# A change to a kernel

A Trainium2 kernel in raw Bass. Each change is traced through the code before it is run; then its result is given, and at the end why.

## The inputs

From the reference program:

~~~python
D_MODEL = 1024
BATCH = 1
SEQ = 512
DEPTH = 2
CHUNK = 64
N_EVEN = (DEPTH + 1) // 2
N_ODD = DEPTH // 2
LRU_WIDTH = 512
LRU_BLOCKS = 8
LRU_BLOCK = LRU_WIDTH // LRU_BLOCKS
LRU_CONV = 4
LRU_C = 8.0
SB_HEADS = 8
SB_HEAD_DIM = 64
SB_WIDTH = SB_HEADS * SB_HEAD_DIM
SB_QBLOCK = 128
EVEN_IN = 2 * LRU_WIDTH + 3 * SB_WIDTH
EVEN_MIX = LRU_WIDTH + SB_WIDTH
SW_HEADS = 16
SW_KV_HEADS = 4
SW_GROUPS = SW_HEADS // SW_KV_HEADS
SW_HEAD_DIM = 64
SW_WINDOW = 128
SW_WINDOW_CHUNKS = SW_WINDOW // CHUNK
ODD_IN = (SW_HEADS + 2 * SW_KV_HEADS) * SW_HEAD_DIM
ROPE_THETA = 10000.0
D_FF = 2816
FFN_CONV = 3
RMS_EPS = 1e-6
kernel_name = "hybrid_rglru_stickbreak_swa_convffn"
~~~

The reference program's inputs, by name, type and shape:

~~~text
x: float32 [1, 512, 1024]
positions: int32 [1, 512]
even_w_in: float32 [1, 1024, 2560]
even_conv_w: float32 [1, 4, 512]
even_conv_b: float32 [1, 512]
lru_w_a: float32 [1, 8, 64, 64]
lru_b_a: float32 [1, 8, 64]
lru_w_x: float32 [1, 8, 64, 64]
lru_b_x: float32 [1, 8, 64]
lru_lambda: float32 [1, 512]
even_w_out: float32 [1, 1024, 1024]
odd_w_qkv: float32 [1, 1024, 1536]
odd_sinks: float32 [1, 16]
odd_w_o: float32 [1, 1024, 1024]
ffn_w_up: float32 [2, 1024, 5632]
ffn_conv_w: float32 [2, 3, 5632]
ffn_conv_b: float32 [2, 5632]
ffn_w_down: float32 [2, 2816, 1024]
norm_mix_pre: float32 [2, 1024]
norm_mix_post: float32 [2, 1024]
norm_ffn_pre: float32 [2, 1024]
norm_ffn_post: float32 [2, 1024]
~~~

## The kernel

This version passes the check below. Parts that the changes do not touch are left out, as marked.

~~~python
from contextlib import ExitStack
import numpy as np
import concourse.bass as bass
from concourse import mybir
F32 = mybir.dt.float32
F32R = mybir.dt.float32r
BF16 = mybir.dt.bfloat16
I32 = mybir.dt.int32
ALU = mybir.AluOpType
ACT = mybir.ActivationFunctionType
AX = mybir.AxisListType
P = 128
T = 512
D = 1024
DT = D // P
TT = T // P
# ... lines 17 to 29 left out
UK = 8
# ... lines 31 to 33 left out
N_IN, N_OUT, N_UP, N_DOWN, N_QKV = 10, 4, FT, 4 * len(DOWN_K), 6
U_IN = 0
U_OUT = [N_IN, 0]
U_UP = [U_OUT[0] + N_OUT, 0]
U_DOWN = [U_UP[0] + N_UP, 0]
U_QKV = U_DOWN[0] + N_DOWN
U_OUT[1] = U_QKV + N_QKV
U_UP[1] = U_OUT[1] + N_OUT
U_DOWN[1] = U_UP[1] + N_UP
N_UNITS = U_DOWN[1] + N_DOWN
# ... lines 44 to 50 left out
def group_of(u):
    shift = 0
    for layer in range(2):
        if u >= U_DOWN[layer] + N_DOWN:
            shift += G_SHIFT
        elif u >= U_DOWN[layer]:
            return U_DOWN[layer] - shift + (u - U_DOWN[layer]) // len(DOWN_K)
# ... lines 58 to 66 left out
SHIFTED = {2, 7, U_UP[0] + 1, U_QKV, U_QKV + 1, U_QKV + 2, U_UP[1] + 1, *(U_DOWN[0] + 9 + c for c in range(3))}
# ... lines 68 to 76 left out
def pre_sums(p):
    return (DT - 1) * p
# ... lines 79 to 93 left out
    return 16 * sum(slot(v) == slot(u) for v in range(2, u + 1))
def build(nc, io, out):
    es = ExitStack()
    def sem(name):
        return es.enter_context(nc.semaphore(name))
    base = (nc.sbuf_base + 31) // 32 * 32
    where = [base]
    def at(name, shape, dt, offset):
        return nc.alloc_sbuf_tensor_at(name, shape, dt, offset=offset)
    def size(shape, dt):
        n = 2 if dt == BF16 else 4
        for s in shape[1:]:
            n *= s
        return (n + 31) // 32 * 32
    def begin_at(r):
        where[0] += (r - where[0]) % 512
    def place(name, shape, dt):
        t = at(name, shape, dt, where[0])
        where[0] += size(shape, dt)
        return t
    w_raw, w_lo, w_hi = [], [], []
    for s in range(RING):
        w_lo.append(at(f"w_lo{s}", [P, UK, 2, P], F32R, where[0]))
# ... lines 117 to 122 stand in the diff
    hx_hi = place("hx_hi", [P, DT, T], F32R)
    hx_lo_f32 = at("hx_lo_f32", [P, DT, T], F32, where[0])
    hx_lo = place("hx_lo", [P, DT, T], F32R)
    const = place("const", [P, 2 * P + 2], F32)
    ident, ones = (const[:, P * i:P * i + P] for i in range(2))
    inv_freq, rope_sign = const[:, 2 * P:2 * P + 1], const[:, 2 * P + 1:2 * P + 2]
    nearest = place("nearest", [P, T], F32)
    vec = place("vec", [P, V_ROWS0 + 2 * V_ROWSF], F32)
    nlam = place("nlam", [P, LT], F32)
    plam = place("plam", [P, LT], F32)
    narrow = place("narrow", [P, 10, 8], F32)
    std = place("std", [P, TT], F32)
    rcol = place("rcol", [P, TT], F32)
    sink = place("sink", [P, 8], F32)
    nsink = place("nsink", [P, 8], F32)
    sink_row = place("sink_row", [P, 16], F32)
    rbc = place("rbc", [P, T], F32)
    tables_at = where[0]
    cos_t = place("cos_t", [P, T], F32)
    sin_t = place("sin_t", [P, T], F32)
    sumsq_at = where[0]
    sumsq = place("sumsq", [P, T], F32)
    tmp0 = where[0]
# ... lines 146 to 150 left out
    g0 = where[0]
    big0 = g0 + 320
    g_hi = place("g_hi", [P, FT, T], F32R)
    g_lo = place("g_lo", [P, FT, T], F32R)
    where[0] += big0 - g0
    assert where[0] <= nc.sbuf_usable_end, (where[0], nc.sbuf_usable_end)
    sq = [at(f"sq{b}", [P, T], F32, tmp0 + (0, 2, 3)[b] * T * 4) for b in range(3)]
    diag = at("diag", [P, TT, P], F32, tmp0 + T * 4)
    class big:
        at_ = big0
    def inbig(name, shape, dt):
        t = at(name, shape, dt, big.at_)
        big.at_ += size(shape, dt)
        assert big.at_ <= where[0], name
        return t
    SPAN = sum(T - P * j for j in range(TT))
    ROWS_AT = {3: 0, 2: T, 0: 2 * T - P, 1: 2 * T}
    KEYS_AT = {j: ROWS_AT[TT - 1 - j] for j in range(TT)}
    yb_hi = inbig("yb_hi", [P, LT, T], F32R)
    yb_lo = inbig("yb_lo", [P, LT, T], F32R)
    v0 = inbig("v0", [P, TT, LRU], F32)
    q_at = big.at_
    qT = inbig("qT", [P, LT, T], F32)
    K_AT = [big.at_, sumsq_at, tmp0 + 2 * T * 4, tmp0 + 3 * T * 4]
    kT = [inbig("kT0", [P, T], F32), sumsq] + [at(f"kT{2 + i}", [P, T], F32, tmp0 + (2 + i) * T * 4) for i in range(2)]
    sig = [inbig(f"sig{e}", [P, 2 * SPAN], F32) for e in range(2)]
    keep, taken = ([t[:, SPAN * i:SPAN * i + SPAN] for t in sig] for i in range(2))
    w_keys = keep
    warm = at("warm", [P, HALF], F32, big0)
    lru0 = big.at_
    xc = inbig("xc", [P, LT, T], F32)
    ya_hi = at("ya_hi", [P, LT, T], F32R, big.at_)
    lru_a = at("lru_a", [P, LT, T], F32, big.at_)
    lru_r = inbig("lru_r", [P, LT, T], F32)
    ya_lo = at("ya_lo", [P, LT, T], F32R, big.at_)
    lru_i = inbig("lru_i", [P, LT, T], F32)
    gr = at("gr", [P, LT, T], F32, big.at_)
    xc_sw = at("xc_sw", [P, LT, T], F32, big.at_)
    lru_th = inbig("lru_th", [P, LT, T], F32)
    pos_i = at("pos_i", [P, T], I32, big.at_)
    assert big.at_ + T * 4 <= nc.sbuf_usable_end
# ... lines 192 to 201 stand in the diff
        shifted.append((at(f"w_lo_s{s}", [P, UK, 2, P], F32R, a), at(f"w_raw_s{s}", [P, UK, 2, P], F32, a),
                        at(f"w_hi_s{s}", [P, UK, 2, P], F32R, a + UK * 2 * P * 4)))
    for slots, t in ((w_lo, hx_lo), (w_raw, hx_lo_f32)):
        for u in (U_LAST_OUT, U_OUT_END):
            assert OWN_SLOT.index(u) == len(slots) - RING
            slots.append(t[:, :, HALF:T].rearrange("p k (b n) -> p k b n", b=2))
    big.at_ = big0
    y_hi = inbig("y_hi", [P, DT, T], F32R)
    y_lo = inbig("y_lo", [P, DT, T], F32R)
    mix0 = big.at_
    big.at_ = mix0
    qr = inbig("qr", [P, KV, NCH, 2, CHUNK], F32)
    kk = at("kk", [P, KV, T], F32, tmp0)
    assert tmp0 + KV * T * 4 <= big0
    v1 = inbig("v1", [P, TT, KV * HD], F32)
    v1s = inbig("v1s", [P, TT, KV * HD], F32)
    rp, rsw = [], []
    for i in range(2):
        if i:
            w_hi.append(at("w_hi_o", [P, UK, 2, P], F32R, big.at_))
        rp.append([inbig(f"rp{i}{b}", [P, T], F32) for b in range(2)])
        rsw.append([inbig(f"rsw{i}{b}", [P, T], F32) for b in range(2)])
    w_hi.append(at("w_hi_e", [P, UK, 2, P], F32R, q_at))
    for lo, raw, hi in shifted:
        w_lo.append(lo)
        w_raw.append(raw)
        w_hi.append(hi)
# ... lines 229 to 235 stand in the diff
        return ps[:, T * b:T * (b + n)]
    OUT0_BANKS = [6, 0, 4, 2]
    def wide(w):
        return w[:].rearrange("p (k a) b n -> p k (a b n)", a=2)
    def wide_bank(half, t):
        g = group_of(U_DOWN[1])
        if half == 0:
            return bank((group_banks(g), group_banks(g) + 1, 6, 7)[t])
        return bank((group_banks(g + 2), group_banks(g + 2) + 1, turn_bank(0), turn_bank(1))[t])
    def turn_bank(i):
        return group_banks(group_of(U_DOWN[1]) + 1) + i % 2
    def tokens_of(h):
        return slice(HALF * h, HALF * h + HALF)
    def halves(t):
        return t.rearrange("p (h c) -> p h c", h=2)
    def out_tile(u, b0, b):
        if u in HALVED:
            return bank(b0, 2).rearrange("p (h b c) -> p b h c", h=2, b=2)[:, b]
        return halves(bank(b0 + b))
    def group_banks(g):
        if g == G_QKV + N_QKV - 1:
            return 0
# ... lines 258 to 264 left out
    S_BANKS, T_BANK, O_BANK = 4, 6, 7
# ... lines 266 to 272 left out
    warm_ready = sem("warm_ready")
    const_in, nearest_in, vec_in, pos_in, gates_in, sink_in = (sem(n) for n in (
        "const_in", "nearest_in", "vec_in", "pos_in", "gates_in", "sink_in"))
    x_loaded = [sem(f"x_loaded{i}") for i in range(DT)]
    first_in = [sem(f"first_in{n}") for n in range(10)]
    first_hi, first_lo, pregain_in = sem("first_hi"), sem("first_lo"), sem("pregain_in")
    w_loaded = [sem(f"w_loaded{s}") for s in range(RING + len(OWN_SLOT))]
    up_first = sem("up_first")
    w_hi_done, w_lo_done, unit_done, group_evac = (sem(n) for n in (
        "w_hi_done", "w_lo_done", "unit_done", "group_evac"))
    half_mm, half_evac = sem("half_mm"), sem("half_evac")
    hx_hi_done, hx_ready, post_t, x_new, m_first = (sem(n) for n in (
        "hx_hi_done", "hx_ready", "post_t", "x_new", "m_first"))
    sq_done, sum_done, ms_mm, std_done, rcol_done, diag_done, bc_mm, rbc_done = (sem(n) for n in (
        "sq_done", "sum_done", "ms_mm", "std_done", "rcol_done", "diag_done", "bc_mm", "rbc_done"))
    psq_done, psum_done, pms_mm, pstd_done, prcol_done, pdiag_done, pbc_mm = (sem(n) for n in (
        "psq_done", "psum_done", "pms_mm", "pstd_done", "prcol_done", "pdiag_done", "pbc_mm"))
    ahalf_mm, ahalf_evac = sem("ahalf_mm"), sem("ahalf_evac")
    psq_last = sem("psq_last")
    setup_v, setup_a = sem("setup_v"), sem("setup_a")
    xc_swapped = sem("xc_swapped")
    xc_center, xc_tap, gate_mm, gate_act, lru_act, lru_dve = (sem(n) for n in (
        "xc_center", "xc_tap", "gate_mm", "gate_act", "lru_act", "lru_dve"))
    y_hi_done, y_ready = sem("y_hi_done"), sem("y_ready")
    ya_hi_done, ya_ready, yb_hi_done, yb_ready = (sem(n) for n in ("ya_hi_done", "ya_ready", "yb_hi_done", "yb_ready"))
    z_mm, sig_done, left_done, w_done, w_turned, w_copied, av_mm, lru_sq = (sem(n) for n in (
        "z_mm", "sig_done", "left_done", "w_done", "w_turned", "w_copied", "av_mm", "lru_sq"))
    scaled, center, tapped, gelu_done, prod_done, g_hi_done, g_ready = (sem(n) for n in (
        "scaled", "center", "tapped", "gelu_done", "prod_done", "g_hi_done", "g_ready"))
    rope_sw = [[sem(f"rope_swapped{i}{b}") for b in range(2)] for i in range(2)]
    rope_raw, rope_tables, rope_cos, rope_mul, rope_done, v_shift, v_raw = (sem(n) for n in (
        "rope_raw", "rope_tables", "rope_cos", "rope_mul", "rope_done", "v_shift", "v_raw"))
# ... lines 305 to 312 stand in the diff
    def ffn_vec(layer, what, j):
        return FFN_TAPS + V_ROWSF * layer + 2 * FT * what + j
    def gain(which, layer, i):
        c = 16 * which + 8 * layer + i
        return vec[:, c:c + 1]
    def col(c):
        return vec[:, bass.ds(c, 1)] if not isinstance(c, int) else vec[:, c:c + 1]
    def tile_(t, i):
        return t[:, bass.ds(i, 1), :].rearrange("p a t -> p (a t)") if not isinstance(i, int) else t[:, i, :]
    def sw_kw(s, c):
        return HD if s % 2 == 0 and c == 0 else P
    def by_head(t):
        return t.rearrange("p (h c) -> p h c", h=2)
    def y_tokens(t, s):
        kv, hf = s // 2, s % 2
        return t[:, 2 * kv:2 * kv + 2, HALF * hf:HALF * hf + HALF].rearrange("p g (c t) -> p g c t", t=CHUNK)
    def values_out():
        return bank(O_BANK).rearrange("p (c g t) -> p g c t", c=4, g=2)
    def split_at(layer, u):
        return {0: u + 4, 1: None, 2: None}.get(u - U_UP[layer], u + 2)
    block = es.enter_context(nc.Block())
    FIRST_K = [(0, 1), (1, 2), (2, 4), (4, 6), (6, 8)]
    LAST_PIECE = 2 * len(FIRST_K) - 2
# ... lines 336 to 344 left out
    def load_piece(engine, n):
        u, ks = first_piece(n)
        engine.dma_start(w_raw[u][:, ks].rearrange("p k b n -> p k (b n)"), io["even_w_in"][4 + 2 * u][:, ks]).then_inc(first_in[n], 16)
    @block.sync
    def _(sp_):
        def slot_free(u, i=None, per=0):
            if i is not None:
                sp_.wait_ge(unit_done, i * per + (u - RING + 1))
            elif slot_before(u) >= 0:
                sp_.wait_ge(unit_done, slot_before(u) + 1)
        def load(u, src, dst=None):
            sp_.dma_start(w_raw[buffer(u)][:] if dst is None else dst, src).then_inc(w_loaded[slot(u)], 16)
        def cols(w, c0):
            return w[c0 // (2 * P)]
        def whole(s, k=UK):
            return w_raw[s][:, 0:k].rearrange("p k b n -> p k (b n)")
# ... lines 361 to 365 left out
        def load_x(i):
            sp_.dma_start(x[:, i, :], io["x_t"][P * i:P * i + P, :]).then_inc(x_loaded[i], 16)
        load_x(0)
        load_piece(sp_, 0)
        load_piece(sp_, 1)
        load_x(1)
        load_piece(sp_, 2)
        load_piece(sp_, 3)
        for q in (2, 4, 6):
            load_x(q)
            load_piece(sp_, 2 + q)
            load_piece(sp_, 3 + q)
            load_x(q + 1)
        sp_.dma_start(const[:], io["consts"][:, 0:2 * P + 2]).then_inc(const_in, 16)
        sp_.dma_start(nearest[:], io["consts"][:, 2 * P + 2:]).then_inc(nearest_in, 16)
        sp_.dma_start(vec[:, 16:], io["vectors"][:, 16:]).then_inc(vec_in, 16)
        load_cols(2, w_in, order[2])
        sp_.dma_start(pos_i[:], io["positions"][0:1, :].broadcast_to([P, T])).then_inc(pos_in, 16)
        sp_.dma_start(sink_row[:], io["odd_sinks"][0:1, :].broadcast_to([P, 16])).then_inc(sink_in, 16)
        for g, name in enumerate(("lru_w_a", "lru_w_x")):
            wv = io[name][0].rearrange("(i a) c d -> a c i d", a=2)
            for a in range(2):
                r = HD * (a if g == 0 else 1 - a)
                sp_.dma_start(gate_w[r:r + HD, g, :, HD * a:HD * a + HD], wv[a]).then_inc(gates_in, 16)
        for u in range(3, N_IN):
            load_cols(u, w_in, order[u])
            if u == 7:
                sp_.wait_ge(xc_tap, 3 * LT)
                for a in range(2):
                    r = HD * (1 - a)
                    sp_.dma_start(xc_sw[r:r + HD], xc[HD * a:HD * a + HD]).then_inc(xc_swapped, 16)
        for layer in range(2):
            if layer == 1:
                def swap_halves(i):
                    for b in range(2):
                        sp_.wait_ge(rope_raw, 2 * i + b + 1)
                        for a in range(4):
                            c = a ^ 1
                            sp_.dma_start(rsw[i % 2][b][32 * a:32 * a + 32, :], rp[i % 2][b][32 * c:32 * c + 32, :]).then_inc(rope_sw[i % 2][b], 16)
                for j, c0 in enumerate((D, 0, D + KV * HD, 256)):
# ... lines 406 to 410 left out
                sp_.wait_ge(rope_done, 4)
                for kv in range(KV):
                    a, b = kv % 2, 1 - kv % 2
                    sp_.dma_start(kk[HD * b:HD * b + HD, kv, :], kk[HD * a:HD * a + HD, kv, :]).then_inc(k_copied, 16)
                sp_.wait_ge(v_raw, 4)
                sp_.dma_start(v1s[0:64, 1:TT, :], v1[64:128, 0:TT - 1, :]).then_inc(v_shift, 16)
                sp_.dma_start(v1s[64:128, 1:TT, :], v1[0:64, 1:TT, :]).then_inc(v_shift, 16)
                for i in (2, 3, 4):
                    swap_halves(i)
                    load_cols(U_OUT[1] + i - 2, io["odd_w_o"], 256 * (i - 2))
                sp_.wait_ge(unit_done, U_QKV + N_QKV)
                load_cols(U_LAST_OUT, io["odd_w_o"], 768)
                sp_.wait_ge(rope_done, 12)
                sp_.dma_start(last_gain[:], io["norm_ffn_post"][1:2, :].broadcast_to([P, D])).then_inc(last_gain_in, 16)
            if layer == 0:
                for j in range(N_OUT):
                    if U_OUT[0] + j == U_OUT_END:
                        sp_.wait_ge(unit_done, N_IN)
                    load_cols(U_OUT[0] + j, io["even_w_out"], 256 * j)
            w_up = io["ffn_w_up"][layer]
            def load_up(u, j, i=None):
                slot_free(u, i, RING)
                load(u, w_up[bass.ds(j, 1)].rearrange("a p k b n -> p (a k) b n"))
            if layer == 0:
                sp_.wait_ge(av_mm, PAIRS)
            else:
                sp_.wait_ge(o_mm, SW_STEPS)
            for j in range(4):
                load_up(U_UP[layer] + j, j)
            with sp_.Fori(0, 6) as i:
                for j in range(RING):
# ... lines 442 to 447 stand in the diff
                        slot_free(u)
                        load(u, w_down[half, :, k0:k1], wide(w_raw[buffer(u)])[:, 0:k1 - k0])
                continue
            w_down = io["ffn_w_down_0"]
            def load_down(u, c, i, per=0):
                k0, k1 = DOWN_K[c]
                slot_free(u, i if per else None, per)
                column = bass.ds(i, 1) if per else slice(i, i + 1)
                load(u, w_down[column, :, k0:k1].rearrange("a p k n -> p (a k) n"), whole(buffer(u), k1 - k0))
            with sp_.Fori(0, 3) as i:
                for c in range(len(DOWN_K)):
                    load_down(U_DOWN[0] + c, c, i, RING)
            for c in range(len(DOWN_K)):
                load_down(U_DOWN[0] + 9 + c, c, 3)
        for t in range(TT):
            for h in range(2):
                half = slice(h * D // 2, (h + 1) * D // 2)
                sp_.wait_ge(out_done, 2 * t + h + 1)
                sp_.dma_start(out[0, P * t:P * t + P, half], m_tok[:, t, half]).then_inc(stored, 16)
        sp_.wait_ge(stored, 16 * 2 * TT)
    @block.gpsimd
    def _(pool):
        def pre_norm(p):
            for i in range(1, DT):
                pool.wait_ge(sq_done, DT * p + i + 1)
                if i == 1:
                    pool.wait_ge(pms_mm, 2 * p)
# ... lines 475 to 521 left out
    def _(act):
        def split_hi(u, k=UK, i=None, per=RING, cnt=0):
# ... lines 524 to 526 left out
            act.activation(w_hi[buffer(u)][:, 0:k], w_raw[buffer(u)][:, 0:k], ACT.Copy).then_inc(w_hi_done, 1)
        def square(p, i, src):
# ... lines 529 to 532 left out
            act.activation(sq[i % 2][:], src, ACT.Square).then_inc(sq_done, 1)
        def root(p):
            act.wait_ge(ms_mm, p + 1)
            act.activation(std[:], bank(7)[:, 0:TT], ACT.Sqrt, scale=1.0 / D, bias=eps).then_inc(std_done, 1)
        def post_square(bi, q, src):
# ... lines 538 to 545 left out
            if q in (last_square(bi, 0), last_square(bi, 1)):
                act.activation(sq[q % 3][:, 0:HALF], src[:, 0:HALF], ACT.Square).then_inc(psq_done, 1)
                act.activation(sq[q % 3][:, HALF:T], src[:, HALF:T], ACT.Square).then_inc(psq_last, 1)
                return
            act.activation(sq[q % 3][:], src, ACT.Square).then_inc(psq_done, 1)
        def post_root(bi, h):
            act.wait_ge(pms_mm, 2 * bi + h + 1)
            act.activation(std[:, 2 * h:2 * h + 2], bank(7)[:, 2 * h:2 * h + 2], ACT.Sqrt, scale=1.0 / D, bias=eps).then_inc(pstd_done, 1)
        eps = narrow[:, 9, 0:1]
        def first_split_hi(n):
            u, ks = first_piece(n)
            act.wait_ge(first_in[n], 16)
            act.activation(w_hi[u][:, ks], w_raw[u][:, ks], ACT.Copy).then_inc(piece_signal(n, first_hi, w_hi_done), 1)
# ... lines 559 to 570 left out
        for i in range(2, DT):
# ... lines 572 to 577 left out
        for i in (DT - 2, DT - 1):
# ... lines 579 to 596 left out
        def sb_copy(h):
            act.wait_ge(w_turned, h + 1)
            act.activation(w_keys[h % 2], z_of(h), ACT.Copy).then_inc(w_copied, 1)
        def sb_out(p):
            act.wait_ge(av_mm, p + 1)
            act.activation(yb_hi[:, p, :], bank(SB_OUT), ACT.Copy).then_inc(yb_hi_done, 1)
# ... lines 603 to 606 left out
        def lru_gates():
            for t in range(LT):
                for b, (dst, bias) in enumerate(((lru_r, V_BA), (lru_i, V_BX))):
                    act.wait_ge(gate_mm, 2 * t + b + 1)
                    act.activation(dst[:, t, :], gate_bank(2 * t + b), ACT.Sigmoid, bias=col(bias + t)).then_inc(gate_act, 1)
# ... lines 612 to 666 left out
        for t in (0, 2):
            act.wait_ge(lru_dve, 3 + LT + 1 + t // 2)
            act.activation(ya_hi[:, t:t + 2], xc[:, t:t + 2], ACT.Copy).then_inc(ya_hi_done, 1)
# ... lines 670 to 686 left out
        def half_out(bi, h, j, u):
            i = 3 if bi == 1 else 1 + j
            half_square(bi, h, j, u)
            act.activation(m[:, 2 * i:2 * i + 2, tokens_of(h)], halves(out_half_bank(u, h)),
                           ACT.Copy).then_inc(group_evac if h else ahalf_evac, 1)
        def raw(i):
# ... lines 693 to 696 left out
            for b in range(2):
                act.activation(halves(rp[i % 2][b][:]), out_tile(u, group_banks(group_of(u)), b), ACT.Copy,
                               scale=SCALE if i else 1.0).then_inc(rope_raw, 1)
        def boundary(bi, which, layer, last, splits):
            def hi(h, i):
                act.wait_ge(x_new, 2 * DT * bi + DT * h + i + 1)
# ... lines 703 to 713 left out
            for i in range(DT):
# ... lines 715 to 722 left out
            for i in range(DT):
# ... lines 724 to 734 left out
        def ffn_up(layer, j, u, i=None):
# ... lines 736 to 745 left out
            v = split_at(layer, u)
            if v is not None:
                split_hi(v, i=i, cnt=16)
            act.wait_ge(tapped, 4 * f + 3)
            act.activation(cg[:], cg[:], ACT.Gelu_apprx_tanh).then_inc(gelu_done, 1)
            act.wait_ge(prod_done, f + 1)
            act.activation(tile_(g_hi, j), cv[:], ACT.Copy).then_inc(g_hi_done, 1)
        def token_squares(half, t):
            if half == 0 and t == TT - 1:
                act.wait_ge(unit_done, U_DOWN[1] + len(WIDE_K))
            else:
                act.wait_ge(mtok_mm, (TT - 1) * half + t + 1)
            if TT * half + t >= 2:
                act.wait_ge(mtok_sq, TT * half + t - 1)
            act.activation(sq[t % 2][:], wide_bank(half, t), ACT.Square, accum_out=narrow[:, t, half:half + 1]).then_inc(mtok_sq, 1)
        def last_down():
            n = len(WIDE_K)
            for half in range(2):
                for c in range(n):
                    v = U_DOWN[1] + n * half + c + 2
                    if v < N_UNITS:
                        k0, k1 = WIDE_K[(c + 2) % n]
# ... lines 768 to 778 stand in the diff
                        act.wait_ge(tok_sum, t + 1)
                        act.activation(std[:, t:t + 1], narrow[:, t, 4:5], ACT.Sqrt, scale=1.0 / D, bias=eps).then_inc(tok_std, 1)
        def ffn(layer):
            for j in range(3):
                ffn_up(layer, j, U_UP[layer] + j)
            with act.Fori(0, 5) as i:
                for j in range(RING):
                    ffn_up(layer, i * RING + (3 + j), U_UP[layer] + 3 + j, i)
            for j in range(18, FT):
                ffn_up(layer, j, U_UP[layer] + j)
            if layer == 1:
                last_down()
                return
            for mp in range(4):
                for c in range(3):
                    u = U_DOWN[0] + 3 * mp + c
                    v = u + 2
                    if v < U_DOWN[0] + N_DOWN:
                        k0, k1 = DOWN_K[(3 * mp + c + 2) % 3]
                        split_hi(v, k1 - k0)
                    if c == 2 and mp < 3:
                        whole_squares(1, mp, u)
        out_projection(0)
# ... lines 802 to 808 left out
        for t in range(TT):
# ... lines 810 to 826 left out
        def sw_copy(s, q):
# ... lines 828 to 830 left out
            act.activation(probT[s % 2][:, 4 * q:4 * q + 4, :], bank(T_BANK).rearrange("p (e k) -> p e k", k=P),
                           ACT.Copy).then_inc(pt_copied, 1)
        def sw_out(s):
            act.wait_ge(o_mm, s + 1)
            act.activation(y_tokens(y_hi, s), values_out(), ACT.Copy).then_inc(y_hi_done, 1)
# ... lines 836 to 855 left out
    def _(dve):
        def split_lo(u, k=UK, i=None):
            s = buffer(u)
            dve.wait_ge(w_hi_done, u + 1 if i is None else i * RING + (u + 1))
            dve.tensor_tensor(w_lo[s][:, 0:k], w_raw[s][:, 0:k], w_hi[s][:, 0:k], ALU.subtract).then_inc(w_lo_done, 1)
        def split_lo_part(u, k0, k1):
            s = buffer(u)
            dve.wait_ge(w_hi_done, u + 1)
            ins = dve.tensor_tensor(w_lo[s][:, k0:k1], w_raw[s][:, k0:k1], w_hi[s][:, k0:k1], ALU.subtract)
            if k1 == UK:
                ins.then_inc(w_lo_done, 1)
        def split_columns(u):
            s = buffer(u)
            dve.wait_ge(w_hi_done, u + 1)
            for b, done in enumerate((up_first, w_lo_done)):
                dve.tensor_tensor(w_lo[s][:, :, b], w_raw[s][:, :, b], w_hi[s][:, :, b], ALU.subtract).then_inc(done, 1)
        def inverse_rms(p):
# ... lines 873 to 877 left out
            for t in range(TT):
                ins = dve.tensor_scalar(diag[:, t, :], ident, rcol[:, t:t + 1], None, ALU.mult)
            ins.then_inc(diag_done, 1)
        def post_inverse(bi, h):
# ... lines 882 to 884 left out
            for t in (2 * h, 2 * h + 1):
                ins = dve.tensor_scalar(diag[:, t, :], ident, rcol[:, t:t + 1], None, ALU.mult)
# ... lines 887 to 892 left out
        def first_split_lo(n):
            u, ks = first_piece(n)
            piece_wait(dve, n, first_hi, w_hi_done)
            dve.tensor_tensor(w_lo[u][:, ks], w_raw[u][:, ks], w_hi[u][:, ks], ALU.subtract).then_inc(piece_signal(n, first_lo, w_lo_done), 1)
# ... lines 897 to 909 left out
        dve.tensor_copy(w_hi[0][:, 0:1], w_raw[0][:, 0:1]).then_inc(first_hi, 1)
# ... lines 911 to 917 left out
        for i in range(2, DT):
# ... lines 919 to 925 left out
        for i in (DT - 2, DT - 1):
# ... lines 927 to 934 left out
        chain = sem("setup_chain")
# ... lines 936 to 1118 left out
        def boundary(bi, post, pre, last, splits):
            def normed(h, i):
# ... lines 1121 to 1126 left out
                if i:
                    dve.wait_ge(x_new, 2 * DT * bi + DT * h + i)
                dve.scalar_tensor_tensor(out=bank(6 + h)[:, HALF:T], in0=m[:, i, tokens_of(h)], scalar=gain(*post, i),
                                         in1=bank(6 + h)[:, 0:HALF], op0=ALU.mult, op1=ALU.mult).then_inc(post_t, 1)
            def add(h, i):
                dve.wait_ge(post_t, 2 * DT * bi + DT * h + i + 1)
                dve.tensor_tensor(x[:, i, tokens_of(h)], x[:, i, tokens_of(h)], bank(6 + h)[:, HALF:T], ALU.add).then_inc(x_new, 1)
            def lo(h, i):
                dve.wait_ge(hx_hi_done, DT + 2 * DT * bi + DT * h + i + 1)
# ... lines 1136 to 1138 left out
            for h in range(2):
# ... lines 1140 to 1143 left out
                for i in range(DT):
# ... lines 1145 to 1147 left out
                    if i + 2 < DT:
# ... lines 1149 to 1162 left out
        def ffn_up(layer, j, u, i=None):
# ... lines 1164 to 1167 left out
            if i is not None or j or layer:
                dve.wait_ge(tapped, 4 * f)
            dve.tensor_tensor(halves(ug[:]), out_tile(u, b0, 0), halves(rbc[:]), ALU.mult).then_inc(scaled, 1)
            dve.tensor_tensor(halves(uv[:]), out_tile(u, b0, 1), halves(rbc[:]), ALU.mult).then_inc(group_evac, 1)
            for s in (1, 2):
                for b, (src, dst) in enumerate(((ug, cg), (uv, cv))):
                    if s == 1:
                        dve.wait_ge(center, 2 * f + b + 1)
                    else:
                        dve.wait_ge(tapped, 4 * f + b + 1)
                    dve.scalar_tensor_tensor(out=dst[:, s:], in0=src[:, 0:T - s], scalar=col(ffn_vec(layer, 2 - s, j + FT * b)),
                                             in1=dst[:, s:], op0=ALU.mult, op1=ALU.add).then_inc(tapped, 1)
            v = split_at(layer, u)
            if i is None and j == 3:
                split_columns(v)
            elif v is not None:
                split_lo(v, i=i)
            dve.wait_ge(gelu_done, f + 1)
            dve.wait_ge(tapped, 4 * f + 4)
            dve.tensor_tensor(cv[:], cg[:], cv[:], ALU.mult).then_inc(prod_done, 1)
            dve.wait_ge(g_hi_done, f + 1)
            dve.tensor_tensor(tile_(g_lo, j), cv[:], tile_(g_hi, j), ALU.subtract).then_inc(g_ready, 1)
# ... lines 1190 to 1195 stand in the diff
            cols = slice(T * half, T * half + T)
            dve.tensor_tensor(m_tok[:, t, cols], wide_bank(half, t), last_gain[:, cols], ALU.mult).then_inc(mtok_done, 1)
            if half == 0:
                return
            dve.wait_ge(tok_std, t + 1)
# ... lines 1201 to 1207 stand in the diff
                                         in1=x_tok[:, t, part], op0=ALU.mult, op1=ALU.add).then_inc(out_done, 1)
        def last_down():
            n = len(WIDE_K)
            for half in range(2):
                for c in range(n):
                    v = U_DOWN[1] + n * half + c + 2
                    if v < N_UNITS:
                        k0, k1 = WIDE_K[(c + 2) % n]
                        split_lo(v, 2 * (k1 - k0))
                for t in range(TT):
                    token_gains(half, t)
# ... lines 1219 to 1224 stand in the diff
            for j in range(18, FT):
                ffn_up(layer, j, U_UP[layer] + j)
            if layer == 1:
                last_down()
                return
            for mp in range(4):
                for c in range(3):
                    u = U_DOWN[0] + 3 * mp + c
                    v = u + 2
                    if v < U_DOWN[0] + N_DOWN:
                        k0, k1 = DOWN_K[(3 * mp + c + 2) % 3]
                        split_lo(v, k1 - k0)
                    if c == 2 and mp < 3:
                        m_copy(1, mp, u)
        out_projection(0)
        boundary(0, (1, 0), (2, 0), [U_OUT[0] + j for j in (1, 2, 3)], [U_UP[0] + j for j in (1, 2, 3)])
        ffn(0)
        boundary(1, (3, 0), (0, 1), [U_QKV - 1], [U_QKV + j for j in range(3)])
        def rope_finish(i):
            u = ROPE_UNITS[i]
            r, sw = rp[i % 2], rsw[i % 2]
            for b in range(2):
                src = out_tile(u, group_banks(group_of(u)), b)
                dve.wait_ge(rope_sw[i % 2][b], 64 * (i // 2 + 1))
                if i == 0:
                    ins = dve.tensor_tensor(halves(r[b][:]), src, halves(cos_t[:]), ALU.mult)
                else:
                    ins = dve.scalar_tensor_tensor(out=halves(r[b][:]), in0=src, scalar=SCALE, in1=halves(cos_t[:]),
# ... lines 1253 to 1328 left out
    def _(pe):
        def three(dst, s_hi, s_lo, r_hi, r_lo, first, last):
            pe.matmul(dst, s_hi, r_hi, start=first, stop=False)
            pe.matmul(dst, s_hi, r_lo, start=False, stop=False)
            return pe.matmul(dst, s_lo, r_hi, start=False, stop=last)
        def unit_ready(u, i=None):
            pe.wait_ge(w_lo_done, u + 1 if i is None else i * RING + (u + 1))
        def banks_free(g, i=None):
            if i is not None:
                pe.wait_ge(group_evac, i * RING + evacuated(g - 3))
            elif g >= 3:
                q = g - G_QKV
                if 3 <= q <= 7:
                    pe.wait_ge(rope_cos, {3: 2, 4: 4, 5: 6, 6: 8, 7: 10}[q])
                elif q == 8:
                    pe.wait_ge(ex_done, SW_STEPS)
                else:
                    pe.wait_ge(group_evac, evacuated(g - 3))
        def weights(u, k, b):
            s = buffer(u)
            return w_hi[s][:, k, b, :], w_lo[s][:, k, b, :]
        def columns(u, ks, src, b0, k_first=0, k_last=UK - 1, koff=0, signal_first=False, hooks=None):
            for b in range(2):
                for k in ks:
                    if hooks and (b, k) in hooks:
                        hooks[b, k]()
                    last = three(bank(b0 + b), *weights(u, k, b), src[0][:, k + koff, :], src[1][:, k + koff, :],
# ... lines 1356 to 1359 left out
        def tokens(u, b0, hooks):
            s = buffer(u)
            for t in range(TT):
                dst = ps[:, T * b0 + 256 * t:T * b0 + 256 * t + 256]
                tt = slice(P * t, P * t + P)
                for k in range(UK):
                    if (t, k) in hooks:
                        hooks[t, k]()
                    r = [w[s][:, k].rearrange("p b n -> p (b n)") for w in (w_hi, w_lo)]
                    last = three(dst, hx_hi[:, k, tt], hx_lo[:, k, tt], r[0], r[1], k == 0, k == UK - 1)
# ... lines 1370 to 1373 left out
        def mean_square(p):
# ... lines 1375 to 1377 left out
            for t in range(TT):
                last = pe.matmul(bank(7)[:, t:t + 1], sumsq[:, P * t:P * t + P], ones[:, 0:1], start=t == 0, stop=t == TT - 1)
            last.then_inc(ms_mm, 1)
        def post_mean_square(bi, h):
# ... lines 1382 to 1389 left out
            for t in (2 * h, 2 * h + 1):
                c = P * (t - 2 * h)
                srcs = (sumsq[:, P * t:P * t + P], sq[q % 3][:, HALF + c:HALF + c + P])[0:h + 1]
                for i, src in enumerate(srcs):
                    last = pe.matmul(bank(7)[:, t:t + 1], src, ones[:, 0:1], start=i == 0 and t == 2 * h, stop=i == h and t == 2 * h + 1)
# ... lines 1395 to 1429 left out
        def unit(u, src, i=None, hooks=None):
            g = group_of(u)
            banks_free(g, i)
            unit_ready(u, i)
            columns(u, range(UK), src, group_banks(g), signal_first=src is y, hooks=hooks).then_inc(unit_done, 1)
# ... lines 1435 to 1446 left out
        def half(n, between=None):
            u, b = n // 2, n % 2
            dst = bank(half_bank(n))
# ... lines 1450 to 1454 left out
            if u in (2, 7):
                for t in (2 * b, 2 * b + 1):
                    tt = slice(P * t, P * t + P)
                    for k in range(UK):
                        if between:
                            between(UK * (t % 2) + k)
                        r = [w[buffer(u)][:, k].rearrange("p b n -> p (b n)") for w in (w_hi, w_lo)]
                        last = three(dst[:, 256 * (t % 2):256 * (t % 2) + 256], hx_hi[:, k, tt], hx_lo[:, k, tt], r[0], r[1], k == 0, k == UK - 1)
            else:
                for k in range(UK):
                    last = three(dst, *weights(u, k, b), hx_hi[:, k, :], hx_lo[:, k, :], k == 0, k == UK - 1)
# ... lines 1466 to 1484 left out
        def sb_turn(h):
            pe.wait_ge(w_done, h + 1)
            c0 = T * sb_set(h)
            for j in range(TT):
                for q in range(j, TT):
                    c = c0 + KEYS_AT[j] + P * (q - j)
                    last = pe.transpose(ps[:, c:c + P], taken[h % 2][:, ROWS_AT[q] + P * j:ROWS_AT[q] + P * j + P], ident)
            last.then_inc(w_turned, 1)
        def turn_at(h, at):
            return lambda k: sb_turn(h) if k == at else None
        def sb_av(p):
# ... lines 1496 to 1498 left out
            for j in range(TT):
                for e in range(2):
                    c = HD * (2 * p + e)
                    last = pe.matmul(bank(SB_OUT)[HD * e:HD * e + HD, P * j:T], v0[:, j, c:c + HD],
                                     w_keys[e][:, KEYS_AT[j]:KEYS_AT[j] + T - P * j], start=j == 0, stop=j == TT - 1, skip_group_check=True)
            last.then_inc(av_mm, 1)
        def lru_gate(t):
# ... lines 1506 to 1511 left out
            for g, src in enumerate((xc, xc_sw)):
                for a in range(2):
                    rows = slice(HD * (a if g == 0 else 1 - a), HD * (a if g == 0 else 1 - a) + HD)
                    cols = slice(HD * a, HD * a + HD)
                    last = pe.matmul(gate_bank(2 * t + g)[cols, :], gate_w[rows, g, t, cols], src[rows, t, :], start=True, stop=True)
# ... lines 1517 to 1525 left out
        def out_whole(layer, ks, first=False, end=False):
# ... lines 1527 to 1535 left out
        def out_half(layer, j, h, k, first, last):
            u = U_OUT[layer] + j
            hi, lo = mixer_out(layer, k)
            for b in range(2):
                dst = out_half_bank(u, h)[:, tokens_of(b)]
                ins = three(dst, *weights(u, k, b), hi[:, tokens_of(h)], lo[:, tokens_of(h)], first and b == 0, last and b == 1)
            return ins
        def down_half(u, h, k, k0):
            for b in range(2):
                dst = bank(group_banks(group_of(u)) + h)[:, tokens_of(b)]
                ins = three(dst, *weights(u, k - k0, b), g_hi[:, k, tokens_of(h)], g_lo[:, k, tokens_of(h)],
                            k == 0 and b == 0, k == FT - 1 and b == 1)
            return ins
        def first_half(u, h, k):
            for b in range(2):
                dst = bank(group_banks(group_of(u)) + h)[:, tokens_of(b)]
                ins = three(dst, *weights(u, k, b), hx_hi[:, k, tokens_of(h)], hx_lo[:, k, tokens_of(h)], k == 0 and b == 0,
# ... lines 1553 to 1588 left out
        def out_halves(layer):
            bi = 2 * layer
            for h in range(2):
                step = 0
                for j in (1, 2, 3):
# ... lines 1594 to 1598 left out
                    if layer == 1 and h == 1 and j == 3:
                        banks_free(group_of(u))
# ... lines 1601 to 1610 left out
        def down_halves():
            for h in range(2):
                for c, (k0, k1) in enumerate(DOWN_K):
                    u = U_DOWN[0] + 9 + c
                    if h == 0:
                        unit_ready(u)
                        if c == 0:
                            banks_free(group_of(u))
# ... lines 1619 to 1628 left out
        def first_units(bi, u):
            a_copied, evac = a_halves(bi) + (1 if bi == 1 else 3), evacuated(group_of(u) - 1)
            pe.wait_ge(ahalf_evac, a_copied)
            for j in range(2):
                unit_ready(u + j)
                for k in range(UK):
# ... lines 1635 to 1638 left out
                    pe.wait_ge(hx_ready, DT + 2 * DT * bi + k + 1)
                    first_half(u + j, 0, k)
            pe.wait_ge(group_evac, evac)
            for k in range(UK):
                pe.wait_ge(hx_ready, 2 * DT + 2 * DT * bi + k + 1)
# ... lines 1644 to 1647 left out
            if bi == 1:
                banks_free(group_of(u + 2))
# ... lines 1650 to 1654 left out
        def ffn(layer, bi):
# ... lines 1656 to 1659 left out
            banks_free(group_of(u0 + 5))
# ... lines 1661 to 1663 left out
            for j in range(6, 8):
                unit(u0 + j, hx)
            with pe.Fori(2, 6) as i:
                for j in range(RING):
                    unit(u0 + 2 + j, hx, i=i)
            for j in range(20, FT):
                unit(u0 + j, hx)
            if layer == 1:
                return
            g_up = group_of(U_DOWN[0])
            for mp in range(3):
                b0 = group_banks(g_up + mp)
                banks_free(g_up + mp)
                for c, (k0, k1) in enumerate(DOWN_K):
                    u = U_DOWN[0] + 3 * mp + c
                    unit_ready(u)
                    pe.wait_ge(g_ready, k1)
                    columns(u, range(k1 - k0), gg, b0, k_last=FT - 1, koff=k0, signal_first=c == 2).then_inc(unit_done, 1)
        def wide_part(half, t, c):
            u = U_DOWN[1] + len(WIDE_K) * half + c
            k0, k1 = WIDE_K[c]
            r_hi, r_lo = wide(w_hi[buffer(u)]), wide(w_lo[buffer(u)])
            for k in range(k0, k1):
# ... lines 1687 to 1699 stand in the diff
            banks_free(g_end)
            for c in range(n):
                unit_ready(U_DOWN[1] + c)
                pe.wait_ge(g_ready, FT + WIDE_K[c][1])
                for t in range(TT):
                    last = wide_part(0, t, c)
# ... lines 1706 to 1717 stand in the diff
                    last = wide_part(1, t, c)
                last.then_inc(unit_done, 1)
            for c in range(WIDE_TAIL, n):
                unit_ready(U_DOWN[1] + n + c)
            for t in range(TT):
                for c in range(WIDE_TAIL, n):
                    last = wide_part(1, t, c)
                last.then_inc(mtok_mm, 1)
        def sw_scores(s):
            kv, hf = s // 2, s % 2
            if s == 0:
                pe.wait_ge(k_copied, 64)
                pe.wait_ge(v_raw, TT)
            else:
                pe.wait_ge(ex_done, s)
            pe.wait_ge(rope_done, 4 + 2 * (kv + 1))
            for c in range(4):
                kw = sw_kw(s, c)
                k0 = max(CHUNK * (4 * hf + c - 1), 0)
                for h in range(2):
                    rows = slice(HD * h, HD * h + HD)
                    dst = bank(S_BANKS + h)[:, P * c:P * c + kw]
                    last = pe.matmul(dst, qr[rows, kv, 4 * hf + c].rearrange("p g t -> p (g t)"), kk[rows, kv, k0:k0 + kw],
                                     start=True, stop=True)
            last.then_inc(s_mm, 1)
        def sw_turn(s, q):
# ... lines 1744 to 1746 left out
            for c in range(4):
                kw = sw_kw(s, c)
                last = pe.transpose(bank(T_BANK)[0:kw, P * c:P * c + P], prob[s % 2][:, 4 * q + c, 0:kw], ident)
# ... lines 1750 to 1775 left out
        def out_begin(j):
            banks_free(group_of(U_OUT[1] + j))
# ... lines 1778 to 1848 left out
    for layer in range(2):
        rows += [inputs["ffn_conv_w"][layer].reshape(-1, P), inputs["ffn_conv_b"][layer].reshape(-1, P)]
    return np.concatenate(rows).T
def _consts():
# ... lines 1853 to 1857 left out
    half = HD // 2
    c[:, 2 * P] = (10000.0 ** (-np.arange(half) / half)).astype(np.float32)[np.arange(P) % half]
    c[:, 2 * P + 1] = np.where(np.arange(P) % HD < half, -1.0, 1.0)
# ... lines 1861 to 1870 left out
def kernel(**inputs):
# ... lines 1872 to 1880 left out
    out = nc.dram_tensor("out", (1, T, D), F32, kind="ExternalOutput").ap()
# ... lines 1882 to 1884 left out
~~~

## The check

Each version is built for the chip and then run in the instruction-level simulator with its race detector on. The run must end, and the outputs must be finite and agree with the reference within bounds. A version can fail by a data race, a semaphore race, a deadlock, NaN or inf, wrong values, a read of memory that it has not written, or a refusal by the build. The simulator fills memory that was never written with NaN and refuses most reads of bytes that still belong to an earlier tile. The race detector takes semaphore waits and drains, with what follows from them, as order. Queue order serves between TensorE's matmuls and transposes, except in the row-tile case below; on another engine it does not order a compute instruction's write after an earlier compute instruction's read, whatever the distance. It also counts as data races, when nothing orders them, two engines on one PSUM bank and 32-partition quadrant, reads included; two matmuls from different row tiles of one tiling mode into one bank and quadrant; and two Pool instructions in which different Q7 cores both read or both write the same 16 partitions, the cores being counted from each operand's start partition. A wait on an engine's compute instruction covers its earlier compute instructions. Most reads of SBUF or PSUM bytes last written under another tensor's name are refused, padding included.

## Change 1, to the kernel above

~~~diff
--- before.py
+++ after.py
@@ -117,6 +117,7 @@
         w_raw.append(place(f"w_raw{s}", [P, UK, 2, P], F32))
         w_hi.append(place(f"w_hi{s}", [P, UK, 2, P], F32R))
         where[0] += SLOT_PAD
+    x_at = where[0]
     x = place("x", [P, DT, T], F32)
     m_at = where[0]
     m = at("m", [P, DT, T], F32, m_at)
@@ -192,10 +193,10 @@
     gate_w = at("gate_w", [P, 2, LT, P], F32, tables_at)
     ang, turns, angc = (at(n, [P, T], F32, big0 + (24 + i) * T * 4) for i, n in enumerate(("ang", "turns", "angc")))
     for layer in range(2):
-        x_at = big0 + (1 + layer) * DT * T * 4
-        w_lo.append(at(f"w_lo_x{layer}", [P, UK, 2, P], F32R, x_at))
-        w_raw.append(at(f"w_raw_x{layer}", [P, UK, 2, P], F32, x_at))
-        w_hi.append(at(f"w_hi_x{layer}", [P, UK, 2, P], F32R, x_at + DT * T * 4))
+        own_at = big0 + (1 + layer) * DT * T * 4
+        w_lo.append(at(f"w_lo_x{layer}", [P, UK, 2, P], F32R, own_at))
+        w_raw.append(at(f"w_raw_x{layer}", [P, UK, 2, P], F32, own_at))
+        w_hi.append(at(f"w_hi_x{layer}", [P, UK, 2, P], F32R, own_at + DT * T * 4))
     shifted = []
     for s in range(RING):
         a = base + s * (2 * UK * 2 * P * 4 + SLOT_PAD) + SHIFT
@@ -229,7 +230,8 @@
     prob = [inbig(f"prob{b}", [P, 8, P], F32) for b in range(2)]
     probT = [inbig(f"probT{b}", [P, 8, P], F32) for b in range(2)]
     m_tok = at("m_tok", [P, TT, D], F32, m_at)
-    x_tok = at("x_tok", [P, TT, D], F32, m_at + TT * D * 4)
+    x_tok = at("x_tok", [P, TT, D], F32, x_at)
+    x_turn = at("x_turn", [P, TT * D], F32, m_at)
     last_gain = at("last_gain", [P, D], F32, tables_at)
     ps = es.enter_context(nc.psum_tensor("ps", [P, 8 * T], F32))
     def bank(b, n=1):
@@ -305,8 +307,8 @@
     k_copied, sinkm_done = sem("k_copied"), sem("sinkm_done")
     s_mm, smax_done, negm_done, p_done, ex_done, sw_step, pn_done, pt_mm, pt_copied, o_mm = (sem(n) for n in (
         "s_mm", "smax_done", "negm_done", "p_done", "ex_done", "sw_step", "pn_done", "pt_mm", "pt_copied", "o_mm"))
-    last_gain_in, xtok_mm, xtok_copied, mtok_mm, mtok_sq, mtok_done = (sem(n) for n in (
-        "last_gain_in", "xtok_mm", "xtok_copied", "mtok_mm", "mtok_sq", "mtok_done"))
+    last_gain_in, x_turned, x_tok_in, mtok_mm, mtok_sq, mtok_done = (sem(n) for n in (
+        "last_gain_in", "x_turned", "x_tok_in", "mtok_mm", "mtok_sq", "mtok_done"))
     tok_sum, tok_std, tok_rms, out_done, stored = (sem(n) for n in ("tok_sum", "tok_std", "tok_rms", "out_done", "stored"))
     PHASES = [U_IN, U_OUT[0], U_UP[0], U_DOWN[0], U_QKV, U_OUT[1], U_UP[1], U_DOWN[1]]
     FFN_TAPS = V_ROWS0
@@ -442,6 +444,12 @@
                     load_up(U_UP[layer] + 4 + j, i * RING + (4 + j), i)
             if layer == 1:
                 w_down = io["ffn_w_down_1"]
+                sp_.wait_ge(x_turned, DT)
+                for a in range(4):
+                    for b in range(4):
+                        src = x_turn[32 * a:32 * a + 32].rearrange("p (r b j) -> p b r j", b=4, j=32)[:, b]
+                        dst = x_tok[32 * b:32 * b + 32].rearrange("p t (k a j) -> p a (t k) j", a=4, j=32)[:, a]
+                        sp_.dma_start(dst, src).then_inc(x_tok_in, 16)
                 for half in range(2):
                     for c, (k0, k1) in enumerate(WIDE_K):
                         u = U_DOWN[1] + len(WIDE_K) * half + c
@@ -768,11 +776,6 @@
                         split_hi(v, 2 * (k1 - k0))
                     if half == 1 and c == n - 1:
                         act.preload_act_table_set("sqrt_and_others")
-                    if half == 0 and c < 4:
-                        for i in (2 * c, 2 * c + 1):
-                            act.wait_ge(xtok_mm, i + 1)
-                            act.activation(x_tok[:, :, P * i:P * i + P], bank(turn_bank(i)).rearrange("p (t c) -> p t c", c=P),
-                                           ACT.Copy).then_inc(xtok_copied, 1)
                 for t in range(TT):
                     token_squares(half, t)
                     if half == 1:
@@ -1190,6 +1193,7 @@
         def token_gains(half, t):
             if half == t == 0:
                 dve.wait_ge(last_gain_in, 16)
+                dve.wait_ge(x_tok_in, 256)
             dve.wait_ge(mtok_sq, TT * half + t + 1)
             if half == 1:
                 dve.tensor_tensor(narrow[:, t, 4:5], narrow[:, t, 0:1], narrow[:, t, 1:2], ALU.add).then_inc(tok_sum, 1)
@@ -1201,7 +1205,6 @@
             dve.reciprocal(rcol[:, t:t + 1], std[:, t:t + 1]).then_inc(tok_rms, 1)
             dve.wait_ge(tok_rms, t + 1)
             dve.wait_ge(mtok_done, TT + t + 1)
-            dve.wait_ge(xtok_copied, DT)
             for h in range(2):
                 part = slice(h * D // 2, (h + 1) * D // 2)
                 dve.scalar_tensor_tensor(out=m_tok[:, t, part], in0=m_tok[:, t, part], scalar=rcol[:, t:t + 1],
@@ -1219,6 +1222,10 @@
         def ffn(layer):
             for j in range(6):
                 ffn_up(layer, j, U_UP[layer] + j)
+                if layer == 1 and 2 <= j:
+                    dve.wait_ge(x_new, 3 * 2 * DT)
+                    for k in (2 * j - 4, 2 * j - 3):
+                        dve.transpose(x_turn[:].rearrange("p (t k c) -> p k t c", t=TT, k=DT)[:, k], x[:, k, :].rearrange("p (t c) -> p t c", t=TT)).then_inc(x_turned, 1)
             with dve.Fori(0, 4) as i:
                 for j in range(RING):
                     ffn_up(layer, i * RING + (6 + j), U_UP[layer] + 6 + j, i)
@@ -1687,13 +1694,6 @@
                 last = three(wide_bank(half, t), g_hi[:, k, P * t:P * t + P], g_lo[:, k, P * t:P * t + P],
                              r_hi[:, k - k0], r_lo[:, k - k0], k == 0, k == FT - 1)
             return last
-        def turn_x(c):
-            for i in (2 * c, 2 * c + 1):
-                if i >= 2:
-                    pe.wait_ge(xtok_copied, i - 1)
-                for t in range(TT):
-                    last = pe.transpose(bank(turn_bank(i))[:, P * t:P * t + P], x[:, i, P * t:P * t + P], ident)
-                last.then_inc(xtok_mm, 1)
         def last_down():
             g_end = group_of(U_DOWN[1])
             n = len(WIDE_K)
@@ -1706,12 +1706,8 @@
                     if c == n - 1 and t < TT - 1:
                         last.then_inc(mtok_mm, 1)
                 last.then_inc(unit_done, 1)
-                if c < 4:
-                    if c == 0:
-                        banks_free(g_end + 1)
-                    turn_x(c)
+            banks_free(g_end + 1)
             banks_free(g_end + 2)
-            pe.wait_ge(xtok_copied, DT)
             for c in range(WIDE_TAIL):
                 unit_ready(U_DOWN[1] + n + c)
                 for t in range(TT):
~~~

### Trace

1. The diff in order.
 - Hunk 1 records `x_at` before `x`.
 - Hunk 2 renames the loop's `x_at` to `own_at`.
 - Hunk 3 moves `x_tok` to `x_at` and adds `x_turn` [P, 4096] F32 at `m_at`.
 - Hunk 4 replaces `xtok_mm`, `xtok_copied` with `x_turned`, `x_tok_in`.
 - Hunk 5 adds on SP a wait on `x_turned` of 8 and sixteen DMAs from `x_turn` to `x_tok`.
 - Hunk 6 drops the ACT copies into `x_tok`.
 - Hunk 7 adds a DVE wait on `x_tok_in` of 256, and hunk 8 drops its `xtok_copied` wait.
 - Hunk 9 adds eight DVE transposes from `x` to `x_turn` inside layer 1's `ffn_up` loop, j = 2 to 5.
 - Hunks 10 and 11 drop PE's `turn_x` and its waits, and make `banks_free(g_end + 1)` unconditional before the second half.

2. Name shadowing. Does `x_at` still mean the base of `x` when `x_tok` is built? The loop now uses `own_at`, so no printed line overwrites it. `x` is 8·512·4 = 16384 bytes and `x_tok` is 4·1024·4 = 16384 bytes. The sizes match.

3. Values of the turn. A DVE transpose works on 32x32 blocks, as the Trainium skill's Vector page states. For tile k, `x_turn[32a+i, t, k, 32b+j]` receives feature 32a+j of tile k, token 128t+32b+i. The DMA source for (a, b) is rows 32a to 32a+31 at offset 128r+32b+j with r = 8t+k. The destination is `x_tok[32b+i, t, 128k+32a+j]`. That is token-major x, as the final addition needs. The merge `(t k)` has strides 1024 and 128 with eight k, so it is uniform. Sixteen (a, b) pairs cover all of `x_tok`. The mapping is right.

4. Counts. `x_turned` gets 2 increments at each of j = 2, 3, 4, 5, with k = 0,1 then 2,3 then 4,5 then 6,7: total 8 = DT. `x_tok_in` gets 16·16 = 256, the waited value. The wait `x_new` ≥ 3·2·8 = 48 is the last value of boundary bi = 2 (2·8·2 + 8 + 7 + 1). No wait is out of reach: SP issues every up load of layer 1 (4 + 6·3 = 22) before waiting on `x_turned`, and the DVE transposes need none of the down loads. No deadlock is seen here.

5. Overwriting `x`. Could `x` still be read when the DMAs write `x_tok`? The DVE transposes are covered by `x_turned` ≥ 8. The earlier ACT reads feed `hx_hi` and the squares, whose results reach `rbc`, which DVE has already used at j = 0. PE's old reads of `x` in `turn_x` are gone. This appears ordered, though some boundary lines are left out.

6. The bytes of `x_turn`. It stands at `m_at`. What else lives there? Lines 117 to 122 are exactly the six context lines of hunk 1: `w_raw.append`, `w_hi.append`, `where[0] += SLOT_PAD`, `x = place(...)`, `m_at = where[0]`, `m = at("m", ..., m_at)`. The call `at` does not advance `where[0]`. The next line, 123, is `hx_hi = place("hx_hi", [P, DT, T], F32R)`. Hence `hx_hi` occupies `m_at` to `m_at + 16384`, the same bytes as `m`, and `hx_lo` follows at `m_at + 16384`. In the old code `m_tok` lay on `hx_hi` and `x_tok` on `hx_lo`, both written only in `last_down`. So `x_turn` lies exactly on `hx_hi`.

7. Is `hx_hi` dead when `x_turn` is written? In layer 1, PE runs `for j in range(6, 8): unit(u0 + j, hx)`, then `Fori(2, 6)` with `unit(u0 + 2 + j, hx, i=i)`, then units 20 and 21. Each calls `columns` over k = 0..7 with `src[0][:, k + koff, :]`, which is `hx_hi`. All up units to the last read it. DVE writes `x_turn` after unit j = 2 of 22, so the buffer is live.

8. Order between the two, first at j = 5. DVE has just handled unit 5 and transposes k = 6 and 7. Its output for k = 6 is at float offsets 1024t + 768 to 1024t + 895, which in `hx_hi` are columns 256 to 383 of tile 2t+1. PE's unit 6 reads those tiles. Its `banks_free` asks only for the evacuation of the group three earlier, unit 3, which DVE signals before the transposes of j = 3. Nothing makes unit 6 wait for the j = 5 transposes. In the other direction, DVE at j = 5 needs unit 5's results, not unit 6's; its only added wait is `x_new` ≥ 48, a semaphore that DVE itself raises. So PE's reads and DVE's writes of the same SBUF bytes are unordered.

9. At j = 2 the first transposes (k = 0, 1) write offsets 1024t + 0 to 255, columns 0 to 255 of tiles 0, 2, 4, 6. Units 3 to 5 also read `hx`, and `banks_free` lets PE run up to three groups ahead; the exact PE lines there are left out. PE would be inside unit 3 or later while DVE finishes unit 2's chain of scaling, taps, gelu and split.

10. Units that are ordered after the writes do not escape. Unit 8 and later in the loop follow the evacuation of unit 5 and so the j = 4 transposes. They read, as `hx_hi`, bytes last written as `x_turn`. That read is refused, and the values would be raw x in place of the normed input.

11. Remaining places. `m_tok` over `x_turn` is guarded by `x_tok_in` ≥ 256 before the first `m_tok` write, and DVE's 128-partition fp32 SBUF operands look legal. In `last_down`, the old PE wait on `xtok_copied` protected the turn banks. Those banks now take only second-half results, and `banks_free(g_end + 1)` still covers them.

12. Weighing. The fault is certain: `x_turn` overlays `hx_hi` while layer 1's up projection still needs it. It can be met as an unordered DVE write against PE reads, or as a refused read of bytes under another name. The DVE write comes while PE is already reading the same bytes with no semaphore between them, so the race is likely met at the write itself, ahead of a later refused read. The forecast is a data race, with a foreign-bytes read as the close second.

Verdict before the run: it fails with a data race (chance of passing: 3 in 100).

### Result

The version failed with a data race.

~~~text
RaceCondition: Single-core race (core 0)
WRITE(x_turn_149) without proper synchronization with prior op READ(hx_hi_60) which is PE instruction #4207, but this WRITE is only synchronized with PE instructions through #4132.
Prior Instruction I-7888 :  PE Matmult out=[dt.float32@ps_set+2560:[[4096, 128], [1, 512]]] in=[dt.float32r@hx_hi_60_set:[[4096, 128], [1, 512]], dt.float32r@w_lo1_52_set+128:[[2048, 128], [1, 128]]] start_tensor_calc=False stop_tensor_calc=False tile_size=(128, 128) tile_position=(0, 0) 
Current Instruction I-3297 : DVE StreamTranspose wait:S[x_new]>=48 out=[dt.float32@x_turn_149_set:[[4096, 128], [1024, 4], [1, 128]]] in=[dt.float32@x_58_set:[[4096, 128], [1, 512]]]  update:S[x_turned]++1
~~~

## Trying a fix

Step 9 found it: DVE I-3297, the k = 0 transpose, waits only `x_new` >= 48, which DVE itself raises, and its `x_turn` write is ordered only through PE #4132, while PE #4207 reads `hx_hi`. Repair needs other idle bytes: the last eight `g_lo` tiles, copied out before tile 14 is written.

~~~diff
--- before.py
+++ after.py
@@ -232,5 +232,5 @@
     m_tok = at("m_tok", [P, TT, D], F32, m_at)
     x_tok = at("x_tok", [P, TT, D], F32, x_at)
-    x_turn = at("x_turn", [P, TT * D], F32, m_at)
+    x_turn = at("x_turn", [P, TT * D], F32, g0 + (2 * FT - DT) * T * 4)
     last_gain = at("last_gain", [P, D], F32, tables_at)
     ps = es.enter_context(nc.psum_tensor("ps", [P, 8 * T], F32))
@@ -440,9 +440,8 @@
             for j in range(4):
                 load_up(U_UP[layer] + j, j)
-            with sp_.Fori(0, 6) as i:
+            with sp_.Fori(0, 2) as i:
                 for j in range(RING):
                     load_up(U_UP[layer] + 4 + j, i * RING + (4 + j), i)
             if layer == 1:
-                w_down = io["ffn_w_down_1"]
                 sp_.wait_ge(x_turned, DT)
                 for a in range(4):
@@ -451,4 +450,9 @@
                         dst = x_tok[32 * b:32 * b + 32].rearrange("p t (k a j) -> p a (t k) j", a=4, j=32)[:, a]
                         sp_.dma_start(dst, src).then_inc(x_tok_in, 16)
+            with sp_.Fori(2, 6) as i:
+                for j in range(RING):
+                    load_up(U_UP[layer] + 4 + j, i * RING + (4 + j), i)
+            if layer == 1:
+                w_down = io["ffn_w_down_1"]
                 for half in range(2):
                     for c, (k0, k1) in enumerate(WIDE_K):
@@ -1227,4 +1231,6 @@
                     for k in (2 * j - 4, 2 * j - 3):
                         dve.transpose(x_turn[:].rearrange("p (t k c) -> p k t c", t=TT, k=DT)[:, k], x[:, k, :].rearrange("p (t c) -> p t c", t=TT)).then_inc(x_turned, 1)
+            if layer == 1:
+                dve.wait_ge(x_tok_in, 256)
             with dve.Fori(0, 4) as i:
                 for j in range(RING):
~~~

The new bytes are `g_lo` tiles 14 to 21; `prob`, `probT` and the tail of `w_hi_o` there are finished by `x_new` 48. DVE waits for all sixteen copies before j = 6. Those need up loads through unit 9, whose slot needs unit 6 done, and DVE only through j = 5, so no cycle appears. The risk is an unseen reader of `x`, now overwritten earlier, or a second fault around `last_down`. Chance of passing: 82 in 100.

The patched version passed the check.

The patched version passed in the simulator and was not run on a chip. It cures the fault: `hx_hi` keeps its bytes, and `g_lo` is rewritten after the copies. It gives up overlap: DVE waits before j = 6 although the first `g_lo` tile on these bytes, tile 14, is written only at j = 14, and SP holds loads 10 to 21 until the eight transposes are done. The later `x_tok_in` wait is now redundant. The new bytes also take the tail of `rsw11`, which the try does not name. That `prob`, `probT`, `w_hi_o` and `rsw11` are finished by then partly rested on left-out lines.

## Why change 1 failed

The rule is the checker's: semaphore waits and drains, with what follows from them, order two engines. The Trainium skill's architecture page likewise has engines run in parallel, synchronized only through semaphores.

Before the change, `m_tok` was written on these bytes, and `x_tok` on those of `hx_lo`, only in `last_down`, behind signals of PE work that follows its up units.

A chip would be harmed: by the code, units 8 to 21 run after some transposes and would multiply raw x in place of normed input.

The trace in hindsight. The forecast was right. Steps 6 and 7 decided it: the address overlap and the live reads up to unit 21. Step 9 holds the reported transpose; the pair worked in step 8, j = 5 against unit 6, is another instance and is not named by the message.

The result settles step 12's ranking: the race came before the refused read of step 10, which no run showed. In the patched version up units still follow the transposes, but they read `hx_hi` bytes that `x_turn` no longer touches. Its pass also supports, in the simulator, the mapping of step 3 and the early reuse of `x`'s bytes in step 5. Step 5 leaned on left-out boundary lines, and step 9 on left-out PE lines for units 3 to 5.

To carry over. When scratch bytes are rewritten in an earlier phase than before, work out every tensor placed on them. Check that the earlier reads and writes of those bytes are ordered before the new write, and that nothing after it still needs the old contents.
